# A change to a kernel

A Trainium2 kernel in raw Bass. Each change is traced through the code before it is run; then its result is given, and at the end why.

## The inputs

From the reference program:

~~~python
D_MODEL = 1024
BATCH = 1
SEQ = 256
DEPTH = 1
DEC_BATCH = 8
DEC_SEQ = 1
PAST_LEN = 2048
PAGE_SIZE = 128
D_CONV = D_MODEL
CONV_W = 3
N_RET_HEADS = 4
RET_DK = D_MODEL // N_RET_HEADS
RET_DV = 2 * RET_DK
RET_QK = N_RET_HEADS * RET_DK
RET_VDIM = N_RET_HEADS * RET_DV
RET_CHUNK = 128
ROPE_BASE = 10000.0
N_EXPERTS = 32
TOP_K = 4
D_FF = D_MODEL
SWIGLU_ALPHA = 1.702
SWIGLU_LIMIT = 7.0
EXPERT_BLOCK = 128
NORM_EPS = 1e-5
SPLIT_WIDTHS = (D_CONV, D_CONV, D_CONV, RET_QK, RET_QK, RET_VDIM, RET_VDIM, D_MODEL, D_MODEL)
N_IN_COLS = sum(SPLIT_WIDTHS)
kernel_name = "hybrid_conv_retention_moe_step"
_drawn_inputs = setup_inputs
def setup_inputs(seed: int = 0) -> dict:
    key = jax.random.key(seed)
    ks = jax.random.split(key, 20)
    f32 = jnp.float32
    nrm = lambda k, s, sc: jax.random.normal(k, s, f32) * sc
    return {
        "x_prompt": nrm(ks[0], (BATCH, SEQ, D_MODEL), 1.0),
        "x_sample": nrm(ks[1], (DEC_BATCH, DEC_SEQ, D_MODEL), 1.0),
        "state_conv": nrm(ks[2], (DEPTH, DEC_BATCH, CONV_W - 1, D_CONV), 0.5),
        "state_ret": nrm(ks[3], (DEPTH, DEC_BATCH, N_RET_HEADS, RET_DK, RET_DV), 0.1),
        "norm1": 1.0 + nrm(ks[4], (DEPTH, D_MODEL), 0.02),
        "w_in": nrm(ks[5], (DEPTH, D_MODEL, N_IN_COLS), D_MODEL ** -0.5),
        "conv_w": nrm(ks[6], (DEPTH, CONV_W, D_CONV), CONV_W ** -0.5),
        "w_a": nrm(ks[7], (DEPTH, D_CONV, D_MODEL), D_CONV ** -0.5),
        "w_b": nrm(ks[8], (DEPTH, RET_VDIM, D_MODEL), RET_VDIM ** -0.5),
        "w_o": nrm(ks[9], (DEPTH, D_MODEL, D_MODEL), D_MODEL ** -0.5),
        "norm2": 1.0 + nrm(ks[10], (DEPTH, D_MODEL), 0.02),
        "w_router": nrm(ks[11], (DEPTH, D_MODEL, N_EXPERTS), D_MODEL ** -0.5),
        "b_router": nrm(ks[12], (DEPTH, N_EXPERTS), 0.01),
        "w_e1": nrm(ks[13], (DEPTH, N_EXPERTS, D_MODEL, 2 * D_FF), D_MODEL ** -0.5),
        "b_e1": nrm(ks[14], (DEPTH, N_EXPERTS, 2 * D_FF), 0.02),
        "w_e2": nrm(ks[15], (DEPTH, N_EXPERTS, D_FF, D_MODEL), D_FF ** -0.5),
        "b_e2": nrm(ks[16], (DEPTH, N_EXPERTS, D_MODEL), 0.02),
        "norm_f": 1.0 + nrm(ks[17], (D_MODEL,), 0.02),
    }
def setup_inputs(seed=0):
    import zlib
    import numpy as np
    out = dict(_drawn_inputs(seed))
    spreads = {}
    factors = {'b_router': 2.813, 'b_e1': 5.501, 'b_e2': 6.277, 'norm_f': 2.87}
    for name, (base, spread) in spreads.items():
        noise = np.random.default_rng([zlib.crc32(name.encode()), seed]).standard_normal(out[name].shape)
        drawn = base * np.exp(spread * noise) if base else spread * noise
        out[name] = __import__('jax').numpy.asarray(drawn.astype(out[name].dtype))
    for name, factor in factors.items():
        out[name] = (out[name] * factor).astype(out[name].dtype)
    return out
~~~

## The kernel

This version passes the check below. Parts that the changes do not touch are left out, as marked.

~~~python
import concourse.bass as bass
from concourse import mybir
from contextlib import ExitStack
import numpy as np
F32 = mybir.dt.float32
BF16 = mybir.dt.bfloat16
I32 = mybir.dt.int32
ALU = mybir.AluOpType
ACT = mybir.ActivationFunctionType
AX = mybir.AxisListType
D = 1024
LP = 256
NS = 8
T = LP + NS
TT = 3
ROWS = (128, 128, NS)
KD = D // 128
H = 4
DK = D // H
DV = 2 * DK
NV = DV // 128
PAST = 2048
E = 32
TOP = 4
SLOTS = 64
PAIRS = E // 2
MAX_ROUNDS = -(-T // SLOTS)
ALPHA = 1.702
LIMIT = 7.0
EPS = 1e-5
PRIMED = 1
# ... lines 32 to 37 stand in the diff
SPLITS = ((0, 2, 0, D), (0, 0, 0, D), (1, 2, 0, D), (1, 0, 0, D),
          (0, 1, 0, D // 2), (0, 1, D // 2, D), (1, 1, 0, D // 2), (1, 1, D // 2, D))
# ... lines 40 to 50 left out
WIDE_SLOTS = RING_SLOTS + 2
# ... lines 52 to 54 left out
C_ID = 0
C_TRI = C_ID + 128
C_KDEC = C_TRI + 128
C_SLOT = C_KDEC + 2 * H
C_THR = C_SLOT + SLOTS
C_PICK = C_THR + MAX_ROUNDS
C_COS = C_PICK + E + 2
C_SIN, C_COSK, C_SINK = C_COS + T, C_COS + 2 * T, C_COS + 3 * T
C_MASK = C_COS + 4 * T
N_CONST = C_MASK + H * LP
# ... lines 65 to 112 left out
        for half in range(2):
# ... lines 114 to 120 left out
def filling_alone(r, half, n, last):
    late = slot_of(half, n) >= WIDE_SLOTS // 2
# ... lines 123 to 142 left out
def laid_out_tail(inputs):
    p = np.arange(128)
    same_row = (p[:, None] % 32 == p[None, :] % 32).astype(np.float32)
# ... lines 146 to 152 stand in the diff
def mixer_order():
    main = []
    def proj(name, work=3.6):
        main.extend([(("proj", name, j), work) for j in range(4)])
    for h in range(H):
# ... lines 158 to 168 stand in the diff
        if turned:
            main.insert(len(main) - 2, turned.pop())
# ... lines 171 to 174 left out
    now, last, n = 0.0, 0.0, 0
    values_at = {}
    for event, work in main:
# ... lines 178 to 195 left out
        if n < H * NS and n // NS in values_at and now - values_at[n // NS] > VALUES_TO_STEP \
# ... lines 197 to 200 left out
            last = now
# ... lines 202 to 204 left out
    for name in ("wa", "gb", "wb"):
        for g in range(2):
            order += [("proj", (name, g), j) for j in range(4)]
    at = {e: i for i, e in enumerate(order)}
# ... lines 209 to 215 stand in the diff
    def use(name, bank):
        count[bank] += 1
        plan[name] = (bank, count[bank])
# ... lines 219 to 241 left out
    for n, (t, g) in enumerate([(0, 0), (0, 1), (1, 0), (1, 1)]):
        use(("hT", t, g), 5 + n % 3)
    use("logits", 1)
# ... lines 245 to 253 stand in the diff
    plan, uses = bank_plan(order)
    ctx = ExitStack()
    with ctx:
        def sb(name, shape, dt=F32):
            return ctx.enter_context(nc.sbuf_tensor(name, shape, dt))
        def sem(name):
            return ctx.enter_context(nc.semaphore(name))
        ring = sb("ring", [128, RING, CH])
        hx = sb("hx", [128, TT, D])
        cst = sb("cst", [128, N_CONST])
# ... lines 264 to 266 left out
        router = sb("router", [128, KD, E])
# ... lines 268 to 272 left out
        arena = sb("arena", [128, 21700])
        def view(at, *dims):
            n = int(np.prod(dims))
            assert at + n <= 21700
            v = arena[:, at:at + n]
            if len(dims) == 2:
                v = v.rearrange("p (a b) -> p a b", a=dims[0])
            if len(dims) == 3:
                v = v.rearrange("p (a b c) -> p a b c", a=dims[0], b=dims[1])
            return v
# ... lines 283 to 289 left out
        sg = view(6592, 2, 4, T)
        qT = view(8704, 4, T)
# ... lines 292 to 307 stand in the diff
        cc = view(8704, 4, T)
        U = view(9760, 4, T + 2)
# ... lines 310 to 314 left out
        gbs = view(8704, KD, T)
        xn2 = [view(0, D), cst[:, C_COS:C_COS + D], view(1024, D)]
# ... lines 317 to 327 stand in the diff
        pick = view(2240, SLOTS).bitcast(BF16).rearrange("p (e s) -> p e s", e=2)
        xgT = view(0, KD, 128)
        gcl = view(1024, 2, 512)
        ucl = view(15072, 2, 512)
        sig = view(16096, 2, 512)
# ... lines 333 to 335 left out
        actT = view(17120, 2, 512)
        ysb = view(18144, D)
        pgT = view(21344, LP + 32)
# ... lines 339 to 355 left out
        psum = [ctx.enter_context(nc.psum_tensor(f"bank{n}", [128, 512], F32)) for n in range(8)]
        cos, sin = cst[:, C_COS:C_COS + T], cst[:, C_SIN:C_SIN + T]
        cosk, sink = cst[:, C_COSK:C_COSK + T], cst[:, C_SINK:C_SINK + T]
        ident = cst[:, C_ID:C_ID + 128]
# ... lines 360 to 363 left out
        v_kept_dram = nc.dram_tensor("v_kept", (len(DEFERRED), 128, 2, DV), F32, kind="Internal").ap()
        k_kept_dram = nc.dram_tensor("k_kept", (len(DEFERRED), 128, 2, DK), F32, kind="Internal").ap()
# ... lines 366 to 382 left out
        qk_ready = sem("qk_ready")
        vs_out = [sem("vs_out0"), sem("vs_out1")]
        gate_sig, st_out = sem("gate_sig"), sem("st_out")
# ... lines 386 to 388 left out
        vb_in = [sem(f"vb_in{n}") for n in range(2)]
        S_scaled, S_new, S_read = sem("S_scaled"), sem("S_new"), sem("S_read")
# ... lines 391 to 397 stand in the diff
        sumsq2, mean2, root2 = sem("sumsq2"), sem("mean2"), sem("root2")
        part_ready, rest_ready, parts_zero = sem("part_ready"), sem("rest_ready"), sem("parts_zero")
        h_decode, xps_ready = sem("h_decode"), sem("xps_ready")
        xn2_ready, below_max, gate_exp = sem("xn2_ready"), sem("below_max"), sem("gate_exp")
        selected, routed, rounds_ready = sem("selected"), sem("routed"), sem("rounds_ready")
# ... lines 403 to 405 left out
        pg_turned, pgT_ready = sem("pg_turned"), sem("pgT_ready")
        up_done, g_clip, u_clip, sig_ready, ug_ready, act_ready = (sem("up_done"), sem("g_clip"), sem("u_clip"),
                                                                   sem("sig_ready"), sem("ug_ready"), sem("act_ready"))
        act_turned, actT_ready, down_done = sem("act_turned"), sem("actT_ready"), sem("down_done")
        y_ready, y_hi_ready = sem("y_ready"), sem("y_hi_ready")
        combined, added, round_done = sem("combined"), sem("added"), sem("round_done")
        hs_zero, hs_ready, tail_in, pad_zero = sem("hs_zero"), sem("hs_ready"), sem("tail_in"), sem("pad_zero")
# ... lines 413 to 417 left out
        def fill(pe, name):
            bank, n = plan[name]
            if n > 1:
                pe.wait_ge(emptied[bank], n - 1)
            return psum[bank]
        def fills(ins, name):
            ins.then_inc(filled[plan[name][0]], 1)
        def read(eng, name):
            bank, n = plan[name]
            eng.wait_ge(filled[bank], n)
            return psum[bank]
        def empties(ins, name):
            ins.then_inc(emptied[plan[name][0]], 1)
        def was_read(eng, name):
            bank, n = plan[name]
            eng.wait_ge(emptied[bank], n)
        def was_filled(eng, name):
            bank, n = plan[name]
            eng.wait_ge(filled[bank], n)
# ... lines 437 to 440 left out
        def _(sp):
# ... lines 442 to 487 left out
            def load_pair(it, pair, half, first=False, alone=False, last=False):
# ... lines 489 to 502 left out
                for n in FIRST_ORDER if first else range(PAIR_CHUNKS):
                    at = slot_of(half, n)
# ... lines 505 to 527 left out
            sp.wait_ge(rounds_ready, 1)
            rounds = sp.value_load(rounds_i[0:1, 0:1], min_val=1, max_val=MAX_ROUNDS)
            with sp.If(rounds > 1):
                with sp.Fori(1, rounds) as r:
                    load_pair(r * PAIRS, 0, 0, alone=True)
                    load_rest(r)
# ... lines 534 to 541 stand in the diff
                sp.dma_start(o["y_sample"][:, 0, 256 * j:256 * (j + 1)], hs[32 * j:32 * j + NS, :]).then_inc(y_out, 16)
            sp.wait_ge(y_scaled, 1)
            sp.dma_start(o["y_prompt"][0, 0:128, :], hx[:, 0, :]).then_inc(y_out, 16)
            sp.wait_ge(y_scaled, 2)
            sp.dma_start(o["y_prompt"][0, 128:256, 0:512], hx[:, 1, 0:512]).then_inc(y_out, 16)
            sp.wait_ge(y_out, 16 * 7)
            sp.wait_ge(kept_out, 16 * len(DEFERRED))
        @block.gpsimd
        def _(pool):
            pool.memset(stat[:, :], 1.0).then_inc(const_set, 1)
            pool.memset(ones[:, :], 1.0).then_inc(const_set, 1)
# ... lines 553 to 593 left out
            pool.wait_ge(rT_ready, H)
            was_filled(pool, ("ss", H - 1))
            pool.memset(pgT[:, T:LP + 32], 0.0).then_inc(pad_zero, 1)
            pool.dma_start(b1[0:E, :], a["b_e1"][0]).then_inc(late_in, 16)
            pool.dma_start(b2[0:E, :], a["b_e2"][0]).then_inc(late_in, 16)
# ... lines 599 to 607 stand in the diff
            pool.memset(xps[:, :], 0.0).then_inc(parts_zero, 1)
            def rest(i):
# ... lines 610 to 615 left out
                else:
                    src, dst = xn2[t][0:n, lo:hi], xp[:, t, 2, lo:hi] if t < 2 else sample_part[0:n, 2, :]
                    pool.wait_ge(rest_ready, SPLITS.index((0, t, lo, hi)) + 1)
# ... lines 619 to 624 stand in the diff
            pool.wait_ge(rounds_ready, 1)
            rounds = pool.value_load(rounds_i[0:1, 0:1], min_val=1, max_val=MAX_ROUNDS)
            pool.wait_ge(routed, 1)
            with pool.Fori(0, rounds) as r:
                with pool.Fori(0, PAIRS) as pair:
                    it = r * PAIRS + pair
                    e = 2 * pair + 2
                    pool.wait_ge(P_ready, 2 * it + (2 + PRIMED))
                    pool.tensor_copy(rgc[:, :, :, :], rg[:, :, :, bass.ds(e, 2)]).then_inc(cols_ready, 1)
                    pool.wait_ge(pick_read, it + (1 + PRIMED))
                    pool.tensor_copy(pick[:, :, :],
                                     cst[:, bass.ds(e + C_PICK, 2)].rearrange("p (e o) -> p e o", o=1)
                                     .to_broadcast([128, 2, SLOTS])).then_inc(pick_ready, 1)
                pool.wait_ge(cols_ready, PAIRS * (r + 1))
# ... lines 639 to 646 left out
        def _(ac):
# ... lines 648 to 657 left out
            for event in order:
                what, *which = event
                if what == "prep":
                    n = which[0]
                    ac.wait_ge(S_in[n % 3], 16 * (n // 3 + 1))
                    ac.activation(S[n % 3], S[n % 3], ACT.Copy, scale=gamma(n // NS)).then_inc(S_scaled, 1)
                    continue
                if what == "dot":
# ... lines 666 to 668 left out
                    if n >= 2:
                        was_h, was_b = divmod(n - 2, NS)
                        if was_b == NS - 1:
# ... lines 672 to 689 stand in the diff
                            ac.wait_ge(vs_out[(h - 1) % 2], 64 * ((h - 1) // 2 + 1))
                        empties(ac.activation(vs_sb[:, :], bank[:, 0:128], ACT.Copy), event)
                elif what == "vs":
# ... lines 693 to 695 left out
                elif what == "kt":
                    bank = read(ac, event)
                    if h == H - 1:
                        ac.wait_ge(saved, 32)
                    for t in range(2):
                        ins = ac.activation(ktok[:, t, :], bank[:, DK * t:DK * (t + 1)], ACT.Copy,
                                            scale=cst[:, C_KDEC + 2 * h + t:C_KDEC + 2 * h + t + 1])
                    empties(ins, event)
                elif what == "out":
                    for g in range(2):
                        use = ("out", h, g)
                        bank = read(ac, use)
                        empties(ac.activation(rT[:, NV * h + 2 * g:NV * h + 2 * g + 2, 0:LP],
                                              bank[:, :].rearrange("p (a q) -> p a q", a=2), ACT.Copy), use)
# ... lines 710 to 725 stand in the diff
                    ac.dma_start(o["ret_prompt"][0, 0, h].rearrange("(k p) v -> p k v", p=128), st[:, :, :]).then_inc(st_out, 16)
                elif what == "sqr":
                    was_read(ac, ("rsT", h))
# ... lines 729 to 733 left out
                elif what == "ss":
# ... lines 735 to 737 left out
                    empties(ac.activation(rinv[:, :], bank[:, 0:T], ACT.Sqrt, scale=1.0 / DV, bias=stat[:, 15:16]), event)
                elif what == "ct":
# ... lines 740 to 746 stand in the diff
                            was_read(ac, ("ct", g))
                        ac.dma_start(o["conv_prompt"][0, 0], ctok[0:2, :]).then_inc(ctok_out, 16)
                        ac.dma_start(o["conv_sample"][0, :, 1, :], ctok[2:2 + NS, :]).then_inc(ctok_out, 16)
                elif what == "proj":
                    (name, g), j = which
                    if name == "g":
# ... lines 753 to 755 left out
                        ac.activation(sg[:, g % 2, j, :], bank[:, 0:T], ACT.Sigmoid).then_inc(gate_sig, 1)
# ... lines 757 to 782 left out
            use = ("wo", 2, 0)
# ... lines 784 to 799 left out
            ac.wait_ge(rest_ready, SPLITS.index((1, 2, 0, D)) + 1)
            ac.wait_ge(part_ready, SPLITS.index((1, 2, 0, D)) + 1)
            for part in range(3):
                ac.activation(xps[32 * part:32 * part + NS, :], sample_part[0:NS, part, :], ACT.Copy).then_inc(xps_ready, 1)
            ac.wait_ge(hs_zero, 1)
            for j in range(4):
                ac.activation(hs[32 * j:32 * j + NS, :], hx[0:NS, 2, 256 * j:256 * (j + 1)], ACT.Copy).then_inc(hs_ready, 1)
            for c in range(2):
                was_read(ac, ("wo", 1, c))
            ac.wait_ge(xps_ready, 3)
# ... lines 810 to 812 left out
            def low_half(g):
                ac.wait_ge(gathered, 2 * g + (1 + PRIMED))
# ... lines 815 to 850 stand in the diff
            for n, (t, c) in enumerate(ADD_TILES):
                ac.wait_ge(added, ADDS * PAIRS * rounds + (n + 2))
                ac.activation(squares3[:, n, :], hx[:, t, 512 * c:512 * (c + 1)], ACT.Square,
# ... lines 854 to 862 left out
                if n == 1:
                    ac.wait_ge(hs_summed, 1)
                    ac.activation(stat[:, 7:8], psum[3][:, 0:1], ACT.Sqrt, scale=1.0 / D, bias=stat[:, 15:16]).then_inc(hs_root, 1)
            ac.wait_ge(inv3, 2)
            ac.wait_ge(gained, 1)
            ac.activation(y_gained, y_gained, ACT.Copy, scale=stat[:, 11:12]).then_inc(y_last, 1)
# ... lines 869 to 875 stand in the diff
            for primed in (P_ready, xg_hi):
                v.sem_inc(primed, PRIMED)
            v.sem_inc(added, ADDS)
            def own(ins):
                steps[0] += 1
                ins.then_inc(dve, 1)
# ... lines 882 to 930 left out
            def rotate(event):
# ... lines 932 to 947 left out
                v.wait_ge(qk_ready, qk[0])
            qk = [0]
            for event in order:
                what, *which = event
                if what == "prep":
# ... lines 953 to 958 left out
                    v.scalar_tensor_tensor(S[n % 3][:, 1, :], vb[n % 2], ks[:, h % 2, NS + b:NS + b + 1],
                                           S[n % 3][:, 1, :], ALU.mult, ALU.add).then_inc(S_new, 1)
                elif what == "dot":
# ... lines 962 to 968 stand in the diff
                elif what == "step" and which[0] % NS == NS - 1:
                    h = which[0] // NS
                    empties(v.tensor_copy(rs_t[:, :], read(v, ("rs", h))[:, 0:128]), ("rs", h))
# ... lines 972 to 982 left out
                elif what == "ss":
# ... lines 984 to 991 left out
                        ins = v.tensor_tensor(rT[:, NV * h + j, :], rT[:, NV * h + j, :], sg[:, h % 2, j, :], ALU.mult)
# ... lines 993 to 1002 stand in the diff
                    settle()
                elif what == "sc":
# ... lines 1005 to 1008 left out
                    own(v.tensor_tensor(sc[:, 0:LP], bank[:, 0:LP], mask(h, LP), ALU.mult))
# ... lines 1010 to 1016 stand in the diff
                        was_read(v, ("proj", ("ch", g), j))
# ... lines 1018 to 1030 left out
                elif what == "proj":
                    (name, g), j = which
# ... lines 1033 to 1039 stand in the diff
                            normalize()
                        if (name, g, j) == ("q", 0, 3):
# ... lines 1042 to 1050 left out
                    elif name == "ch":
                        bank = read(v, event)
# ... lines 1053 to 1058 stand in the diff
                        empties(v.tensor_tensor(U[:, j, 2:T + 2], bank[:, 0:T], cc[:, j, :], ALU.mult), event)
                    elif name == "cb":
# ... lines 1061 to 1076 left out
            def turned(t, g):
                n = ROWS[t]
                use = ("hT", t, g)
# ... lines 1080 to 1209 left out
            rounds = v.value_load(rounds_i[0:1, 0:1], min_val=1, max_val=MAX_ROUNDS)
# ... lines 1211 to 1228 left out
            def activate(it, e):
                v.wait_ge(up_done, 2 * it + (e + 1))
                v.tensor_scalar(gcl[:, e, :], psum[2 * e][:, :], LIMIT, None, ALU.min).then_inc(g_clip, 1)
                v.tensor_scalar(ucl[:, e, :], psum[2 * e + 1][:, :], LIMIT, -LIMIT, ALU.min, ALU.max).then_inc(u_clip, 1)
                v.wait_ge(g_clip, 2 * it + e + 1)
                v.wait_ge(u_clip, 2 * it + e + 1)
                v.scalar_tensor_tensor(ucl[:, e, :], ucl[:, e, :], 1.0, gcl[:, e, :], ALU.add, ALU.mult).then_inc(ug_ready, 1)
                v.wait_ge(ug_ready, 2 * it + e + 1)
                v.wait_ge(sig_ready, 2 * it + e + 1)
                v.tensor_tensor(acts[:, e, :], ucl[:, e, :], sig[:, e, :], ALU.mult).then_inc(act_ready, 1)
            def expert_pair(r, pair, first=False):
                it = r * PAIRS + pair
                if not first:
                    add_results(it - 1)
                activate(it, 0)
                one_hots(it + 1, it + 1)
                activate(it, 1)
                high_half(it + 1)
                for e in range(2):
                    v.wait_ge(down_done, 2 * it + e + 1)
                    v.tensor_copy(ysb[SLOTS * e:SLOTS * (e + 1), 0:512], psum[Y_BANKS[e]][0:64, :]).then_inc(y_ready, 1)
            with v.Fori(0, rounds) as r:
                expert_pair(r, 0, first=True)
                v.wait_ge(hs_ready, 4)
                with v.Fori(1, PAIRS) as pair:
                    expert_pair(r, pair)
# ... lines 1255 to 1267 left out
        def _(pe):
            at = [0]
# ... lines 1270 to 1275 left out
            first = {}
# ... lines 1277 to 1310 left out
            for event in order:
# ... lines 1312 to 1381 left out
                elif what == "step":
                    n = which[0]
                    h, b = divmod(n, NS)
                    use = ("rs", h)
# ... lines 1386 to 1436 left out
            def route_logits(t, ks=range(KD)):
# ... lines 1438 to 1440 left out
                for g in range(2 if t < 2 else 1):
                    if 4 * g in ks:
                        was_read(pe, ("hT", t, g))
                for k in ks:
# ... lines 1445 to 1460 stand in the diff
                for j in range(4):
# ... lines 1462 to 1472 left out
            route_logits(2)
# ... lines 1474 to 1484 stand in the diff
                for s in range(t + 1):
# ... lines 1486 to 1515 left out
            rounds = pe.value_load(rounds_at, min_val=1, max_val=MAX_ROUNDS)
# ... lines 1517 to 1541 left out
            def expert_pair(r, pair, two, half, first=False, alone=False, last=False):
                it = r * PAIRS + pair
                g = it
                two = r * (PAIRS // 2) + two
                def slot_ready(n):
                    at = slot_of(half, n)
# ... lines 1548 to 1553 left out
                def first_layer(e, ks):
                    for k in ks:
                        if e == 0 and k in (0, 4):
                            pe.wait_ge(xg_hi if k else xg_lo, g + (1 + PRIMED))
                        n = W1_CHUNKS * e + k // W1_KS
                        if k >= 0 and k % W1_KS == 0:
                            slot_ready(n)
                        for q in range(2):
                            for side in range(2):
                                out = psum[2 * e + q][64 * side:64 * (side + 1), :]
                                c = D * q + 512 * side
                                if k < 0:
                                    pe.matmul(out, pick[:, e, :], bp[:, c:c + 512], start=True, stop=False)
                                else:
                                    ins = pe.matmul(out, xgT[:, k, 64 * e:64 * (e + 1)],
                                                    held(n, 2 * D * (k % W1_KS) + c), start=False, stop=k == KD - 1)
                        if k >= 0 and k % W1_KS == W1_KS - 1:
# ... lines 1571 to 1579 stand in the diff
                    first_layer(0, range(6, KD))
                pe.wait_ge(P_ready, 2 * g + (2 + PRIMED))
                for t, n in enumerate(ROWS):
                    ins = pe.transpose(psum[TURN_BANKS[0]][:, 128 * t:128 * t + n],
# ... lines 1584 to 1590 stand in the diff
                    pe.wait_ge(act_ready, 2 * it + e + 1)
                    for k in range(4):
                        ins = pe.transpose(psum[TURN_BANKS[e]][:, 128 * k:128 * (k + 1)], acts[:, e, 128 * k:128 * (k + 1)], ident)
                    ins.then_inc(act_turned, 1)
                def second_layer(e, fs):
                    if fs[0] == 0:
# ... lines 1597 to 1601 left out
                        pe.wait_ge(actT_ready, 2 * it + (e + 1))
                    for f in fs:
# ... lines 1604 to 1612 left out
                        if f % W2_FS == W2_FS - 1:
                            ins.then_inc(down_done if f == KD - 1 else chunk_used, 1)
                first_layer(1, range(-1, 4))
# ... lines 1616 to 1624 stand in the diff
                expert_pair(r, 0, 0, 0, first=True)
                expert_pair(r, 1, 0, 1, alone=True)
# ... lines 1627 to 1631 left out
                pe.wait_ge(xg_lo, PAIRS * r + (PAIRS + 1 + PRIMED))
                pe.wait_ge(xg_hi, PAIRS * r + (PAIRS + 1 + PRIMED))
# ... lines 1634 to 1636 left out
            pe.matmul(psum[3][:, 0:1], same_row, stat[:, 4:5], start=True, stop=True).then_inc(hs_summed, 1)
# ... lines 1638 to 1657 left out
~~~

## The check

Each version is built for the chip and then run in the instruction-level simulator with its race detector on. The run must end, and the outputs must be finite and agree with the reference within bounds. A version can fail by a data race, a semaphore race, a deadlock, NaN or inf, wrong values, a read of memory that it has not written, or a refusal by the build. The simulator fills memory that was never written with NaN and refuses most reads of bytes that still belong to an earlier tile. The race detector takes semaphore waits and drains, with what follows from them, as order. Queue order serves between TensorE's matmuls and transposes, except in the row-tile case below; on another engine it does not order a compute instruction's write after an earlier compute instruction's read, whatever the distance. It also counts as data races, when nothing orders them, two engines on one PSUM bank and 32-partition quadrant, reads included; two matmuls from different row tiles of one tiling mode into one bank and quadrant; and two Pool instructions in which different Q7 cores both read or both write the same 16 partitions, the cores being counted from each operand's start partition. A wait on an engine's compute instruction covers its earlier compute instructions. Most reads of SBUF or PSUM bytes last written under another tensor's name are refused, padding included.

## Change 1, to the kernel above

~~~diff
--- before.py
+++ after.py
@@ -32,6 +32,7 @@
 ADDS = 5
 ADD_BANKS = (3, 6, 7, 4, 2)
 TURN_BANKS = (5, 3)
+LATE_BANKS = (0, 1)
 Y_BANKS = (4, 2)
 ADD_TILES = ((0, 0), (0, 1), (1, 0), (1, 1))
 TILE_ORDER = (2, 0, 1)
@@ -146,7 +147,7 @@
     return np.concatenate([same_row, np.repeat(inputs["norm_f"].reshape(4, 256), 32, axis=0)], axis=1)
 PROJ_BANKS = 3
 RS_BANK, TURN_BANK, SUM_BANK = 3, 4, 5
-DEFERRED = (2, 3)
+DEFERRED = (0, 1, 2)
 STEP_EVERY = 6.2
 VALUES_TO_STEP = 18.0
 CONV_ORDER = (("cc", 0), ("ch", 0), ("cc", 1), ("cb", 0), ("ch", 1))
@@ -158,11 +159,16 @@
         if h % 2 == 0:
             proj(("q", h // 2))
             proj(("k", h // 2))
-        main.extend([(("v", h, 2), 2.2), (("vs", h), 0.0), (("v", h, 0), 7.0), (("qs", h), 0.0), (("kt", h), 0.5),
-                     (("sc", h), 1.4), (("v", h, 1), 7.0)])
-        proj(("g", h))
-        main.append((("out", h), 2.7))
-        main.append((("save", h), 0.0) if h in DEFERRED else (("st", h), 3.6))
+        main.extend([(("v", h, 2), 2.2), (("vs", h), 0.0), (("v", h, 0), 7.0), (("qs", h), 0.0)])
+        if h == 0:
+            main.append((("kt", h), 1.0))
+        main.extend([(("sc", h), 1.4), (("v", h, 1), 7.0)])
+        if h in DEFERRED:
+            proj(("g", h))
+            main.extend([(("out", h), 2.7), (("save", h), 0.0)])
+        else:
+            main.extend([(("kt", h), 1.0), (("out", h), 2.7), (("st", h), 3.6)])
+            proj(("g", h))
     turned = []
     for n, g in CONV_ORDER + (("ga", 0), ("cb", 1)):
         proj((n, g))
@@ -209,7 +215,7 @@
     assert len(at) == len(order)
     assert at["ss", H - 2] < at["proj", ("ga", 0), 0]
     for h in range(H - 2):
-        assert at["ss", h] < at["proj", ("g", h + 2), 0] and at["rsT", h] < at["qs", h + 2]
+        assert at["ss", h] < at["proj", ("g", h + 2), 0] and (h + 3 >= H or at["rsT", h] < at["qs", h + 3])
     return order
 def bank_plan(order):
     count, plan = [0] * 8, {}
@@ -245,9 +251,11 @@
     use("last_logits", 6)
     use("rank", 2)
     use("count", 1)
-    for i, h in enumerate(DEFERRED):
-        use(("st", h, 0), (0, 3)[i])
-        use(("st", h, 1), (4, 2)[i])
+    use(("st", 0, 0), 0)
+    use(("st", 0, 1), 4)
+    use(("kt", 1), 3)
+    use(("st", 1, 0), 3)
+    use(("st", 1, 1), 2)
     return plan, count
 def build(nc, a, o):
     order = mixer_order()
@@ -292,16 +300,16 @@
         kT = view(9760, 4, T)
         rot = view(10816, 4, T)
         v_sb = view(11872, 2, DV)
-        values = [v_sb, v_sb, v_sb, view(14000, 2, DV)]
+        values = [v_sb, view(14000, 2, DV), v_sb, view(14000, 2, DV)]
         vs_sb = view(12896, 128)
         ktok = view(13024, 2, DK)
         sc = view(13536, 384)
-        st = view(14000, 2, DV)
+        st = v_sb
         sq = view(15100, NV, T)
         rinv = view(16160, T)
         rq = view(16424, 2, DV)
         one_col = view(21576, 63)
-        qv = view(21640, 2, 2 * NS)
+        qv = view(21640, 3, 2 * NS)
         ks = view(17448, 2, 2 * NS)
         S = [view(17480 + 1024 * n, 2, DV) for n in range(3)]
         vb = [view(20552 + 512 * n, DV) for n in range(2)]
@@ -317,11 +325,13 @@
         hT = view(8704, KD, T)
         ws = view(0, D)
         route = view(19168, 20, E)
-        squares2 = [view(10816, D), view(10816 + 3 * D // 2, D), view(18144, D)]
+        squares2 = [view(10816, D), view(10816 + 3 * D // 2, D), view(0, D)]
         xp = view(10816, 3 * 2 * D // 2).bitcast(BF16).rearrange("p (t n d) -> p t n d", n=3, t=2)
-        v_kept = [view(15072, 2, DV), view(16096, 2, DV)]
-        k_kept = [view(17120, 2, DK), view(17632, 2, DK)]
-        st_kept = [cst[:, C_COS + at:C_COS + at + D].rearrange("p (k v) -> p k v", k=2) for at in (D, 0)]
+        v_kept = [view(15072, 2, DV), view(1024, 2, DV), hx[:, 2, :].rearrange("p (t v) -> p t v", t=2)]
+        kT_kept = [None, [arena[:, 18144 + at:18144 + at + DK] for at in (0, DK)],
+                   [arena[:, 14784:14784 + DK], router[:, :, :].rearrange("p k e -> p (k e)")]]
+        k_kept = [view(17120, 2, DK), view(18656, 2, DK), view(19168, 2, DK)]
+        st_kept = [view(16096, 2, DV)] + [cst[:, C_COS + at:C_COS + at + D].rearrange("p (k v) -> p k v", k=2) for at in (D, 0)]
         xps = view(13888, D // 2).bitcast(BF16)
         P = view(2048, TT * 2 * SLOTS // 2).bitcast(BF16).rearrange("p (t s) -> p t s", s=SLOTS)
         Pg = view(14400, TT * 2, SLOTS)
@@ -391,7 +401,10 @@
         rq_half, rq_ready, rq_used = sem("rq_half"), sem("rq_ready"), sem("rq_used")
         sq_ready, sq_half, sq_sum = sem("sq_ready"), sem("sq_half"), sem("sq_sum")
         rT_ready, ctok_out, merged_ready = sem("rT_ready"), sem("ctok_out"), sem("merged_ready")
-        saved, kept_in, kept_read = sem("saved"), sem("kept_in"), sem("kept_read")
+        saved, kept_read = sem("saved"), sem("kept_read")
+        kept_in = [sem(f"kept_in{h}") for h in DEFERRED]
+        ktok_ready = sem("ktok_ready")
+        kT_turned, late_ktok, late_state, late_read = sem("kT_turned"), sem("late_ktok"), sem("late_state"), sem("late_read")
         kept_out = sem("kept_out")
         prepared = sem("prepared")
         late_in = sem("late_in")
@@ -534,8 +547,9 @@
             sp.wait_ge(up_done, 2 * PAIRS * rounds)
             sp.dma_start(slots[0][:, 0:384], a["tail"]).then_inc(tail_in, 16)
             sp.dma_start(nfb, a["norm_f"].rearrange("(o n) -> o n", o=1).to_broadcast([128, D])).then_inc(tail_in, 16)
-            sp.wait_ge(kept_read, 2 * len(DEFERRED))
-            for i, h in enumerate(DEFERRED):
+            sp.wait_ge(kept_read, 4)
+            sp.wait_ge(late_read, 2 * rounds)
+            for i, h in ((1, 1), (2, 2)):
                 sp.dma_start(o["ret_prompt"][0, 0, h].rearrange("(k p) v -> p k v", p=128), st_kept[i]).then_inc(kept_out, 16)
             sp.wait_ge(hs_out, 1)
             for j in range(4):
@@ -599,9 +613,11 @@
             pool.dma_start(n2b[:, :], a["norm2"][0:1, :].to_broadcast([128, D])).then_inc(late_in, 16)
             pool.wait_ge(prepared, 1)
             pool.wait_ge(saved, 32 * len(DEFERRED))
-            for i in range(len(DEFERRED)):
-                pool.dma_start(v_kept[i], v_kept_dram[i]).then_inc(kept_in, 16)
-                pool.dma_start(k_kept[i], k_kept_dram[i]).then_inc(kept_in, 16)
+            pool.dma_start(v_kept[0], v_kept_dram[0]).then_inc(kept_in[0], 16)
+            pool.dma_start(k_kept[0], k_kept_dram[0]).then_inc(kept_in[0], 16)
+            for t in range(2):
+                pool.dma_start(kT_kept[1][t], k_kept_dram[1][:, t, :]).then_inc(kept_in[1], 16)
+            pool.dma_start(kT_kept[2][0], k_kept_dram[2][:, 0, :]).then_inc(kept_in[2], 16)
             pool.wait_ge(merged_ready, KD)
             pool.tensor_copy(pick[:, :, :], cst[:, C_PICK:C_PICK + 2].rearrange("p (e o) -> p e o", o=1)
                              .to_broadcast([128, 2, SLOTS])).then_inc(pick_ready, 1)
@@ -619,6 +635,12 @@
                 pool.tensor_tensor(dst, src, is_part, ALU.subtract).then_inc(rest_ready, 1)
             for i in range(4):
                 rest(i)
+            pool.wait_ge(xps_ready, 3)
+            pool.dma_start(v_kept[1], v_kept_dram[1]).then_inc(kept_in[1], 16)
+            pool.wait_ge(hs_ready, 4)
+            pool.dma_start(v_kept[2], v_kept_dram[2]).then_inc(kept_in[2], 16)
+            was_filled(pool, "last_logits")
+            pool.dma_start(kT_kept[2][1], k_kept_dram[2][:, 1, :]).then_inc(kept_in[2], 16)
             pool.wait_ge(gathered, 2 + PRIMED)
             for i in range(4, len(SPLITS)):
                 rest(i)
@@ -672,18 +694,16 @@
                             was_filled(ac, ("rs", was_h))
                         else:
                             ac.wait_ge(rq_used, (NS - 1) * was_h + was_b + 1)
-                    ac.activation(rq[:, n % 2, :], S[n % 3][:, 0, :], ACT.Copy, scale=qv[:, h % 2, b:b + 1]).then_inc(rq_half, 1)
+                    ac.activation(rq[:, n % 2, :], S[n % 3][:, 0, :], ACT.Copy, scale=qv[:, h % 3, b:b + 1]).then_inc(rq_half, 1)
                     continue
                 h = which[0]
                 if what == "v":
                     t = which[1]
                     bank = read(ac, event)
                     if t < 2:
-                        if t == 0 and h >= 1:
-                            if h == H - 1:
-                                ac.wait_ge(st_out, 16 * (H - len(DEFERRED)))
-                            else:
-                                was_filled(ac, ("st", h - 1, 1))
+                        if t == 0 and h >= 2:
+                            was_filled(ac, ("out", h - 2, 1))
+                            ac.wait_ge(saved, 32 * (h - 1))
                         empties(ac.activation(values[h][:, t, :], bank[:, :], ACT.Copy), event)
                     else:
                         if h >= 1:
@@ -710,16 +730,21 @@
                 elif what == "save":
                     for t in range(2):
                         was_read(ac, ("v", h, t))
-                    was_read(ac, ("kt", h))
-                    i = DEFERRED.index(h)
-                    ac.dma_start(v_kept_dram[i], values[h]).then_inc(saved, 16)
-                    ac.dma_start(k_kept_dram[i], ktok[:, :, :]).then_inc(saved, 16)
+                    ac.dma_start(v_kept_dram[h], values[h]).then_inc(saved, 16)
+                    if h == 0:
+                        was_read(ac, ("kt", h))
+                        ac.dma_start(k_kept_dram[h], ktok[:, :, :]).then_inc(saved, 16)
+                    else:
+                        hh = 2 * (h % 2)
+                        ac.wait_ge(qk_ready, 8 * (h // 2 + 1))
+                        ac.dma_start(k_kept_dram[h], kT[:, hh:hh + 2, 0:LP]).then_inc(saved, 16)
                 elif what == "st":
                     for g in range(2):
                         use = ("st", h, g)
                         bank = read(ac, use)
-                        if g == 0 and h >= 1:
-                            ac.wait_ge(st_out, 16 * h)
+                        if g == 0:
+                            was_filled(ac, ("out", H - 2, 1))
+                            ac.wait_ge(saved, 32 * len(DEFERRED))
                         empties(ac.activation(st[:, g, :], bank[:, :], ACT.Copy), use)
                     for g in range(2):
                         was_read(ac, ("st", h, g))
@@ -740,7 +765,7 @@
                     bank = read(ac, event)
                     if h == 0:
                         was_filled(ac, ("out", H - 1, 1))
-                        ac.wait_ge(saved, 32 * len(DEFERRED))
+                        was_filled(ac, ("st", H - 1, 1))
                     empties(ac.activation(ctok[0:NS + 2, 512 * h:512 * (h + 1)], bank[0:NS + 2, :], ACT.Copy), event)
                     if h == 1:
                         for g in range(2):
@@ -815,36 +840,59 @@
                 ac.activation(xgT[:, 0:4, :], psum[6][:, :].rearrange("p (k s) -> p k s", k=4), ACT.Copy).then_inc(xg_lo, 1)
             def state_half(i, g):
                 ac.activation(st_kept[i][:, g, :], read(ac, ("st", DEFERRED[i], g))[:, :], ACT.Copy).then_inc(kept_read, 1)
+            def ktok_half(i, t, bank):
+                return ac.activation(k_kept[i][:, t, :], bank[:, DK * t:DK * (t + 1)], ACT.Copy,
+                                     scale=cst[:, C_KDEC + 2 * i + t:C_KDEC + 2 * i + t + 1])
             ac.wait_ge(xn2_ready, 4)
             state_half(0, 0)
             state_half(0, 1)
             low_half(0)
             ac.wait_ge(below_max, 1)
             ac.activation(route[:, 3:6, :], route[:, 3:6, :], ACT.Exp).then_inc(gate_exp, 1)
+            ac.wait_ge(kept_read, 2)
+            ac.dma_start(o["ret_prompt"][0, 0, 0].rearrange("(k p) v -> p k v", p=128), st_kept[0]).then_inc(st_out, 16)
             split(1, 1, 0, D // 2)
             split(1, 1, D // 2, D)
+            bank = read(ac, ("kt", 1))
+            for t in range(2):
+                ins = ktok_half(1, t, bank)
+            empties(ins, ("kt", 1))
             ac.wait_ge(rest_ready, len(SPLITS))
             state_half(1, 0)
             state_half(1, 1)
+            ac.wait_ge(st_out, 32)
             ac.wait_ge(rounds_ready, 1)
             rounds = ac.value_load(rounds_i[0:1, 0:1], min_val=1, max_val=MAX_ROUNDS)
+            def expert_pair(r, pair, late=False):
+                it = r * PAIRS + pair
+                ac.wait_ge(pg_turned, it + (1 + PRIMED))
+                ac.wait_ge(pad_zero, 1)
+                ac.activation(pgT[:, 0:T], psum[TURN_BANKS[0]][:, 0:T], ACT.Copy).then_inc(pgT_ready, 1)
+                for e in range(2):
+                    ac.wait_ge(g_clip, 2 * it + e + 1)
+                    ac.activation(sig[:, e, :], gcl[:, e, :], ACT.Sigmoid, scale=ALPHA).then_inc(sig_ready, 1)
+                    if late and e == 1:
+                        for g in range(2):
+                            ac.wait_ge(late_state, 2 * r + g + 1)
+                            ac.activation(st_kept[2][:, g, :], psum[LATE_BANKS[g]][:, :], ACT.Copy).then_inc(late_read, 1)
+                    if e == 0:
+                        low_half(it + 1)
+                    ac.wait_ge(act_turned, 2 * it + e + 1)
+                    ac.activation(actT[:, e, :], psum[TURN_BANKS[e]][:, :], ACT.Copy).then_inc(actT_ready, 1)
+                    if late and e == 0:
+                        ac.wait_ge(routed, 1)
+                        ac.wait_ge(kT_turned, r + 1)
+                        for t in range(2):
+                            ktok_half(2, t, psum[LATE_BANKS[1]]).then_inc(late_ktok, 1)
+                for e in range(2):
+                    ac.wait_ge(down_done, 2 * it + e + 1)
+                    ac.activation(ysb[SLOTS * e:SLOTS * (e + 1), 512:1024], psum[Y_BANKS[e]][64:128, :], ACT.Copy)\
+                        .then_inc(y_hi_ready, 1)
             with ac.Fori(0, rounds) as r:
-                with ac.Fori(0, PAIRS) as pair:
-                    it = r * PAIRS + pair
-                    ac.wait_ge(pg_turned, it + (1 + PRIMED))
-                    ac.wait_ge(pad_zero, 1)
-                    ac.activation(pgT[:, 0:T], psum[TURN_BANKS[0]][:, 0:T], ACT.Copy).then_inc(pgT_ready, 1)
-                    for e in range(2):
-                        ac.wait_ge(g_clip, 2 * it + e + 1)
-                        ac.activation(sig[:, e, :], gcl[:, e, :], ACT.Sigmoid, scale=ALPHA).then_inc(sig_ready, 1)
-                        if e == 0:
-                            low_half(it + 1)
-                        ac.wait_ge(act_turned, 2 * it + e + 1)
-                        ac.activation(actT[:, e, :], psum[TURN_BANKS[e]][:, :], ACT.Copy).then_inc(actT_ready, 1)
-                    for e in range(2):
-                        ac.wait_ge(down_done, 2 * it + e + 1)
-                        ac.activation(ysb[SLOTS * e:SLOTS * (e + 1), 512:1024], psum[Y_BANKS[e]][64:128, :], ACT.Copy)\
-                            .then_inc(y_hi_ready, 1)
+                expert_pair(r, 0)
+                expert_pair(r, 1, late=True)
+                with ac.Fori(2, PAIRS) as pair:
+                    expert_pair(r, pair)
             ac.activation(stat[:, 13:14], stat[:, 12:13], ACT.Sqrt)
             ac.wait_ge(added, ADDS * PAIRS * rounds + 1)
             ac.activation(squares3[:, 4, 0:256], hs[:, :], ACT.Square, accum_out=stat[:, 4:5]).then_inc(hs_squared, 1)
@@ -869,7 +917,6 @@
             ac.wait_ge(y_last, 1)
             ac.dma_start(o["y_prompt"][0, 128:256, 512:D], y_gained).then_inc(y_out, 16)
             ac.wait_ge(row0_out, 16)
-            ac.wait_ge(st_out, 16 * (H - len(DEFERRED)))
         @block.vector
         def _(v):
             steps = [0]
@@ -962,7 +1009,7 @@
                     n = which[0]
                     h, b = divmod(n, NS)
                     v.wait_ge(rq_half, n + 1)
-                    v.scalar_tensor_tensor(rq[:, n % 2, :], S[n % 3][:, 1, :], qv[:, h % 2, NS + b:NS + b + 1],
+                    v.scalar_tensor_tensor(rq[:, n % 2, :], S[n % 3][:, 1, :], qv[:, h % 3, NS + b:NS + b + 1],
                                            rq[:, n % 2, :], ALU.mult, ALU.add).then_inc(rq_ready, 1)
                     v.wait_ge(rq_ready, n + 1)
                     v.sem_inc(S_read, 1)
@@ -993,10 +1040,10 @@
                     ins.then_inc(rT_ready, 1)
                 elif what == "qs":
                     h = which[0]
-                    if h >= 2:
-                        was_filled(v, ("rs", h - 2))
+                    if h >= 3:
+                        was_filled(v, ("rs", h - 3))
                     for half in range(2):
-                        own(v.tensor_copy(qv[:, h % 2, NS * half:NS * (half + 1)], qT[:, 2 * (h % 2) + half, LP:T]))
+                        own(v.tensor_copy(qv[:, h % 3, NS * half:NS * (half + 1)], qT[:, 2 * (h % 2) + half, LP:T]))
                         v.tensor_copy(ks[:, h % 2, NS * half:NS * (half + 1)], kT[:, 2 * (h % 2) + half, LP:T])\
                             .then_inc(qs_ready, 1)
                     v.wait_ge(qs_ready, 2 * (h + 1))
@@ -1010,7 +1057,8 @@
                     empties(v.tensor_tensor(sc[:, LP:384], bank[:, LP:384], mask(h, 128), ALU.mult), event)
                 elif what == "taps":
                     g = which[0]
-                    v.wait_ge(saved, 32 * len(DEFERRED))
+                    was_filled(v, ("st", H - 1, 1))
+                    v.wait_ge(st_out, 16)
                     def tap(j, i):
                         return par[:, 4 * g + j, R_CONV + i:R_CONV + i + 1]
                     for j in range(4):
@@ -1033,7 +1081,8 @@
                     if name in ("q", "k"):
                         if (name, g, j) == ("q", 1, 0):
                             was_filled(v, ("sc", 1))
-                            was_filled(v, ("kt", 1))
+                        if (name, g, j) == ("k", 1, 1):
+                            v.wait_ge(saved, 64)
                         if j % 2 == 1:
                             rotate(event)
                         if (name, g, j) == ("q", 0, 1):
@@ -1053,6 +1102,7 @@
                         was_read(v, ("proj", ("cc", g), j))
                         if (g, j) == (0, 0):
                             was_filled(v, ("out", H - 1, 1))
+                            v.wait_ge(saved, 32 * len(DEFERRED))
                             own(v.memset(U[:, :, 0:2], 0.0))
                         if (g, j) == (1, 0):
                             was_filled(v, ("ct", 0))
@@ -1445,16 +1495,22 @@
                     ins = pe.matmul(psum[plan[bank_of_logits(t)][0]][0:rows, E * t:E * (t + 1)], hT[:, k, 128 * t:128 * t + rows],
                                     router[:, k, :], start=k == 0, stop=k == KD - 1)
                 return ins
-            def final_states(first, last):
-                pe.wait_ge(kept_in, 32 * len(DEFERRED))
+            def final_states(i, first, last):
+                pe.wait_ge(kept_in[i], 16 * (2, 3)[i])
                 for step in range(first, last):
-                    i, g, t = step // 4, step // 2 % 2, step % 2
+                    g, t = divmod(step, 2)
                     use = ("st", DEFERRED[i], g)
                     bank = fill(pe, use) if t == 0 else psum[plan[use][0]]
                     ins = pe.matmul(bank[:, :], k_kept[i][:, t, 128 * g:128 * (g + 1)], v_kept[i][:, t, :],
                                     start=t == 0, stop=t == 1)
                     if t == 1:
                         fills(ins, use)
+            def turn_kept(i, bank):
+                for t in range(2):
+                    for half in range(2):
+                        ins = pe.transpose(bank[:, DK * t + 128 * half:DK * t + 128 * (half + 1)],
+                                           kT_kept[i][half][:, 128 * t:128 * (t + 1)], ident)
+                return ins
             bank = fill(pe, ("wo", 2, 0))
             for k in range(KD):
                 pe.wait_ge(merged_ready, k + 1)
@@ -1474,11 +1530,11 @@
             fills(route_logits(0), "logits")
             route_logits(1, range(0, 4))
             out_product(1, 1, range(4, 8))
-            final_states(0, 1)
+            final_states(0, 0, 1)
             turn(1, 1)
-            final_states(1, 2)
+            final_states(0, 1, 2)
             fills(route_logits(1, range(4, 8)), "last_logits")
-            final_states(2, 4)
+            final_states(0, 2, 4)
             pe.wait_ge(selected, 2)
             bank = fill(pe, "rank")
             for t, rows in enumerate(ROWS):
@@ -1571,9 +1627,12 @@
                             ins.then_inc(up_done if k == KD - 1 else chunk_used, 1)
                 pe.wait_ge(pick_ready, g + 1)
                 if first:
-                    first_layer(0, range(-1, KD))
+                    first_layer(0, range(-1, 4))
+                    pe.wait_ge(kept_in[1], 48)
+                    fills(turn_kept(1, fill(pe, ("kt", 1))), ("kt", 1))
+                    first_layer(0, range(4, KD))
                     pe.wait_ge(added, ADDS * it + ADDS)
-                    final_states(4, 8)
+                    final_states(1, 0, 4)
                 else:
                     first_layer(0, range(-1, 6))
                     combine(it - 1)
@@ -1584,7 +1643,7 @@
                                        Pg[0:n, 2 * t:2 * t + 2, :].rearrange("p e s -> p (e s)"), ident[0:n, 0:n])
                 ins.then_inc(pg_turned, 1)
                 if first:
-                    pe.wait_ge(kept_read, 2 * len(DEFERRED))
+                    pe.wait_ge(kept_read, 4)
                     pe.wait_ge(rest_ready, len(SPLITS))
                 pe.wait_ge(added, ADDS * it + ADDS)
                 def turn_acts(e):
@@ -1616,9 +1675,21 @@
                 gather(g + 1)
                 pe.wait_ge(pgT_ready, it + 1)
                 turn_acts(0)
+                if alone:
+                    pe.wait_ge(kept_in[2], 48)
+                    turn_kept(2, psum[LATE_BANKS[1]]).then_inc(kT_turned, 1)
                 first_layer(1, range(4, KD))
+                if alone:
+                    pe.wait_ge(late_ktok, 2 * r + 2)
+                    for g in range(2):
+                        for t in range(2):
+                            ins = pe.matmul(psum[LATE_BANKS[g]][:, :], k_kept[2][:, t, 128 * g:128 * (g + 1)],
+                                            v_kept[2][:, t, :], start=t == 0, stop=t == 1)
+                        ins.then_inc(late_state, 1)
                 second_layer(0, range(0, 4))
                 turn_acts(1)
+                if alone:
+                    pe.wait_ge(late_read, 2 * r + 2)
                 second_layer(0, range(4, KD))
                 second_layer(1, range(0, KD))
             with pe.Fori(0, rounds) as r:
~~~

### Trace

1. Hunks in order.
- `LATE_BANKS = (0, 1)`. `DEFERRED` grows from (2,3) to (0,1,2).
- Mixer order: `kt` only for heads 0 and 3; `st` only for head 3, before `g`. The `rsT` assertion moves from h+2 to h+3.
- Bank plan: st(0,*) in banks 0 and 4; kt 1 then st(1,0) in bank 3; st(1,1) in bank 2.
- Views: `values[1]` and `values[3]` at 14000; `st = v_sb`; `qv` gets three slots; `squares2[2]` at 0; new places for `v_kept`, `kT_kept`, `k_kept`, `st_kept`.
- Semaphores: `kept_in` becomes a list; `kT_turned`, `late_ktok`, `late_state`, `late_read` are new.
- SP: output of kept states 1 and 2. Pool: kept loads split and spread. ACT: `v`, `save`, `st`, `ct`, kept halves, and a loop split into pairs 0, 1 and 2 onward. DVE: `qv` modulo 3 and new waits. PE: `final_states(i, first, last)`, `turn_kept`, the late state in pair 1.

2. Sizes. `qv` is view(21640, 3, 16), ending at 21688, below 21700. `one_col` ends at 21639. `k_kept[2]` ends at 19680. `router` per partition is 8*32 = 256, which is DK. `k_kept_dram[h]` is [128, 2, 256], the shape of `kT[:, hh:hh+2, 0:LP]`. These fit.

3. Can `saved >= 32`, waited by ACT at v(2,0), be met by head 1's DMAs instead of head 0's? ACT has already issued both pairs, 64 in all. DVE waits `v.wait_ge(saved, 64)` at k(1,1), before `rotate`. If projections take three banks in turn, as `PROJ_BANKS = 3` suggests (the assignment is left out), v(2,0) refills the bank of k(1,2). That bank is emptied by DVE after the 64 wait, and `bank = read(ac, event)` comes first on ACT. On that reading 64 is already known and head 2's saves come later, so the count is unambiguous. The same 64 protects kT for head 1 and `values[3]` for head 3.

4. Could `ktok` for head 3 overwrite head 0's copy still being saved? `if h == H - 1: ac.wait_ge(saved, 32)` follows the 64 point, so that DMA is finished. `st = v_sb` is written after `was_filled(ac, ("out", H - 2, 1))` and `saved` 96, covering head 2's matmul reads and its save.

5. `qv` has three slots. At h=3 the slot reused is 0, guarded by `was_filled(v, ("rs", h - 3))`, so rs 0 has been completed. ACT and DVE readers use `h % 3` alike.

6. Kept loads. For i=0 two DMAs give 32 = 16*2. For i=1 two kT DMAs and one value DMA give 48. For i=2 again 48. PE waits 32, 48 and 48. Each needs every DMA of its own semaphore, so the Trainium skill's warning about several DMAs sharing one semaphore is met.

7. Can Pool block the others? It waits `xps_ready` 3, `hs_ready` 4 and last_logits before `rest(4)`. The ACT producers need `rest_ready` for (1,2,0,D), index 2, so 3, which `rest(0)` to `rest(3)` give. Who increments `hs_zero` is left out. The printed lines show no cycle.

8. Value destinations. `v_kept[2]` is `hx[:, 2, :]`; its load follows `hs_ready` 4, ACT's copy of those rows, and later additions go to tiles 0 and 1 and to `hs`. `v_kept[1]` is view(1024, 2, 512), elements 1024 to 2048. Among the other names there are `xn2[2] = view(1024, D)` and `gcl = view(1024, 2, 512)`. The load waits `xps_ready` 3, after the part and rest work on `xn2[2]`.

9. When does `gcl` get written relative to the reads of `v_kept[1]`? PE in pair 0 runs `first_layer(0, range(-1, 4))`, then kt 1, then `first_layer(0, range(4, KD))`. At k = 7 the last matmul does `ins.then_inc(up_done if k == KD - 1 else chunk_used, 1)`, so up_done = 1. Only afterwards come `pe.wait_ge(added, ADDS * it + ADDS)`, primed to 5 by DVE, and `final_states(1, 0, 4)`.

10. The DVE side, it = 0, e = 0: `v.wait_ge(up_done, 2 * it + (e + 1))` asks for 1, then `v.tensor_scalar(gcl[:, e, :], psum[2 * e][:, :], LIMIT, None, ALU.min)` writes 1024 to 1536. Step 0 of `final_states(1, ...)` has g=0, t=0 and streams `v_kept[1][:, 0, :]`, the same 1024 to 1536; step 2 reads it again for g=1. up_done covers only PE work before its matmul, and these reads come later.

11. Does anything else hold DVE back? With `first=True` there is no `add_results`. `pe.wait_ge(kept_read, 4)` comes after `final_states`, and stops PE, not DVE. ACT's `state_half(1, *)` precedes its Sigmoid, but DVE's first `g_clip` write waits for neither. Lines 1211 to 1228 of DVE are left out; they are unchanged, and in the old layout st(3,*) read values at 16096, the `sig` area that ACT writes behind its own state copies. So `gcl` then needed no such wait. An old wait naming 2 * len(DEFERRED) for `kept_read` would now ask for 6, while only four state halves increment it.

12. Is the overlap possible in time? PE must first pass st(1,0)'s fill on bank 3, which awaits ACT emptying kt 1. The Trainium skill says engines run in parallel and synchronize only through semaphores. Four 512-column matmuls follow up_done while DVE is released by the same increment. Write and read are unordered, and a DVE write ahead of the matmuls would put clipped gates into state 1.

13. Remaining places. Pair 1's `turn_kept(2, psum[LATE_BANKS[1]])` follows `turn_acts(0)`, whose `act_ready` covers both DVE clips of banks 0 and 1. `ktok_half` waits `kT_turned`; the late matmuls wait `late_ktok` 2r+2, and `late_read` 2r+2 comes before PE continues. Those close. `k_kept[2]` overlays `route`, and ACT waits `routed`. `k_kept[1]` lies in `ysb`, written only after `down_done`, which PE raises after its final-state reads.

14. Weighing. The late bank traffic closes on `act_ready`, `late_ktok` and `late_read`. The pair-0 overlap of `gcl` with `v_kept[1]` stays open in every printed line and exists in every run, so a data race between the VectorE write and the TensorE reads is the expected first failure. Only an unseen DVE wait could change that.

Verdict before the run: it fails with a data race (chance of passing: 10 in 100).

### Result

The version failed with a data race.

~~~text
RaceCondition: Single-core race (core 0)
WRITE(arena) without proper synchronization with prior op READ(arena) which is PE instruction #1373, but this WRITE is only synchronized with PE instructions through #1370.
Prior Instruction I-4589 :  PE Matmult wait:S[emptied2]>=35 out=[dt.float32@bank2_set:[[512, 128], [1, 512]]] in=[dt.float32@arena_set+1024:[[21700, 128], [1, 512]], dt.float32@arena_set+18784:[[21700, 128], [1, 128]]] start_tensor_calc=True stop_tensor_calc=False tile_size=(128, 128) tile_position=(0, 0) 
Current Instruction I-2637 : DVE TensorScalarPtr wait:S[up_done]>=R[DVE_tmp_2634] out=[dt.float32@arena_set+1024:[[21700, 128], [1, 512]]] in=[dt.float32@bank0_set:[[512, 128], [1, 512]], 7] op0=AluOpType.min reverse0=False op1=AluOpType.bypass reverse1=False apply_transpose=False is_tensor_scalar_addr=False is_scalar_tensor_tensor=False is_tensor_tensor_scan=False negate_second_output=False  update:S[g_clip]++1
~~~

## Trying a fix

Steps 9 to 12: PE #1373 reads `arena` +1024; DVE's `up_done` wait covers only #1370. Running `final_states(1, 0, 4)` before that increment orders it, `added` moving ahead of bank 3's refill. SP's `kept_out` wait also needs mending: 48 asked, 32 supplied.

~~~diff
--- before.py
+++ after.py
@@ -560,5 +560,5 @@
             sp.dma_start(o["y_prompt"][0, 128:256, 0:512], hx[:, 1, 0:512]).then_inc(y_out, 16)
             sp.wait_ge(y_out, 16 * 7)
-            sp.wait_ge(kept_out, 16 * len(DEFERRED))
+            sp.wait_ge(kept_out, 16 * 2)
         @block.gpsimd
         def _(pool):
@@ -1630,8 +1630,8 @@
                     first_layer(0, range(-1, 4))
                     pe.wait_ge(kept_in[1], 48)
+                    pe.wait_ge(added, ADDS * it + ADDS)
                     fills(turn_kept(1, fill(pe, ("kt", 1))), ("kt", 1))
+                    final_states(1, 0, 4)
                     first_layer(0, range(4, KD))
-                    pe.wait_ge(added, ADDS * it + ADDS)
-                    final_states(1, 0, 4)
                 else:
                     first_layer(0, range(-1, 6))
~~~

The first `up_done` increment now follows all four state matmuls, so DVE's clip is ordered after both reads of each half. Banks 2 and 3 are not accumulating then. PE waits earlier for ACT to empty `kt` 1; the printed ACT lines before it need no `up_done`. SP then waits for exactly its two kept outputs. A hidden overlap around `route`, the late loads or a left-out line remains the main risk. Chance of passing: 70 in 100.

The patched version passed the check.

The pass bears out that putting the state matmuls before the first `up_done` increment orders VectorE's clips after their reads. The patch cures the fault and keeps the change; expert 0's last four k steps no longer run before state 1. In round 0 the moved `added` wait is already primed. No run tested that move or the `kept_out` edit alone; the patched version was not run on a chip. In round 0 a VectorE wait for the `("st", 1, 1)` fill would order the pair too (not run). PE repeats the state matmuls in each later round, so there the count would have to grow with the round.

## Why change 1 failed

A semaphore wait orders VectorE only after the PE work up to the counted increment, as the check's rules have it. Before the change the second saved value lay at 16096, outside `gcl`. The Trainium skill's overview calls unsynchronized access to the same memory a real hazard, so a chip could use clipped gates in state 1 (not run).

A wait for at least a count ends only if the program's increments reach that count, so the final `kept_out` wait may ask for no more than its DMAs give, and asking for all of it covers both outputs.

The trace in hindsight. The forecast was right. Steps 9 and 10 decided it, and they hold.

Step 11 rested on left-out VectorE lines; the message settles that no unseen wait ordered the pair. Step 3 leaned on left-out bank assignments.

The trace missed a second fault: `kept_out` gets two DMA increments in the printed lines, 32, while `sp.wait_ge(kept_out, 16 * len(DEFERRED))` asks for 48. SP would likely never finish (the failing version was not run to that point). The patched version waits for 32.

To carry over. When saved data moves to a new arena view, list every other name on those elements and check that their next writer is ordered after the last reader, directly or through other waits; an earlier increment of the reader's engine does not do that. When a list's length changes, recount each wait computed from it.
